# A change to a kernel

A Trainium2 kernel in raw Bass. Each change is traced through the code before it is run; then its result is given, and at the end why.

## The inputs

From the reference program:

~~~python
D_MODEL = 1024
BATCH = 1
SEQ = 1024
DEPTH = 1
CHUNK = 64
HEAD_DIM = 64
A_HEADS = 8
A_KV_HEADS = 2
A_GROUP = A_HEADS // A_KV_HEADS
A_WINDOW = 128
A_WIN_CHUNKS = A_WINDOW // CHUNK
REL_BUCKETS = 32
REL_MAX_DIST = 128
B_HEADS = 4
B_KEY_DIM = 64
B_VAL_DIM = 64
C_HEADS = 4
C_HEAD_DIM = 64
C_GROUPS = 2
C_STATE = 64
C_CONV = 4
D_HEADS = 4
D_QBLOCK = 128
N_BRANCH = 4
A_Q_W = A_HEADS * HEAD_DIM
A_KV_W = A_KV_HEADS * HEAD_DIM
B_K_W = B_HEADS * B_KEY_DIM
B_V_W = B_HEADS * B_VAL_DIM
C_INNER = C_HEADS * C_HEAD_DIM
C_BC_W = C_GROUPS * C_STATE
C_CONV_DIM = C_INNER + 2 * C_BC_W
D_W = D_HEADS * HEAD_DIM
IN_SPLITS = (A_Q_W, A_KV_W, A_KV_W, B_K_W, B_K_W, B_V_W, B_V_W, C_INNER, C_CONV_DIM, C_HEADS, D_W, D_W, D_W, D_HEADS, N_BRANCH * D_MODEL)
D_IN = sum(IN_SPLITS)
N_EXPERTS = 64
N_EXPERT_GROUPS = 8
TOPK_GROUPS = 4
TOP_K = 6
EXPERT_FF = 256
SHARED_FF = 256
ROUTED_SCALE = 2.5
MOE_BLOCK = 128
MOE_BLOCKS_PER_STEP = 8
DEEPNORM_ALPHA = (2.0 * DEPTH) ** 0.25
~~~

The reference program's inputs, by name, type and shape:

~~~text
x: float32 [1, 1024, 1024]
ln_in_g: float32 [1024]
ln_in_b: float32 [1024]
w_in: float32 [1, 1024, 7432]
a_sinks: float32 [1, 8]
rel_bias: float32 [32, 8]
b_lower_bounds: float32 [1, 256]
b_norm_w: float32 [1, 256]
c_conv_w: float32 [1, 4, 512]
c_conv_b: float32 [1, 512]
c_dt_bias: float32 [1, 4]
c_a_log: float32 [1, 4]
c_d_skip: float32 [1, 4]
c_norm_w: float32 [1, 256]
d_f_bias: float32 [1, 4]
w_br_a: float32 [1, 512, 1024]
w_br_b: float32 [1, 256, 1024]
w_br_c: float32 [1, 256, 1024]
w_br_d: float32 [1, 256, 1024]
w_out: float32 [1, 1024, 1024]
ln1_g: float32 [1, 1024]
ln1_b: float32 [1, 1024]
w_router: float32 [1, 1024, 64]
router_bias: float32 [1, 64]
w_exp_gate: float32 [1, 64, 1024, 256]
w_exp_up: float32 [1, 64, 1024, 256]
w_exp_down: float32 [1, 64, 256, 1024]
w_sh_gate: float32 [1, 1024, 256]
w_sh_up: float32 [1, 1024, 256]
w_sh_down: float32 [1, 256, 1024]
ln2_g: float32 [1, 1024]
ln2_b: float32 [1, 1024]
~~~

## The kernel

This version passes the check below. Parts that the changes do not touch are left out, as marked.

~~~python
from contextlib import ExitStack
import numpy as np
import concourse.bass as bass
from concourse import mybir
F32 = mybir.dt.float32
BF16 = mybir.dt.bfloat16
U32 = mybir.dt.uint32
I32 = mybir.dt.int32
ALU = mybir.AluOpType
ACT = mybir.ActivationFunctionType
AX = mybir.AxisListType
P = 128
D = 1024
T = 1024
KT = D // P
NT = T // P
HALF = 512
HD = 64
# ... lines 19 to 22 left out
NE, TOPK, GROUPS, TOPG = 64, 6, 8, 4
FF = 256
# ... lines 25 to 42 left out
R3 = R2 + 8192
WK = R3 + 6400
# ... lines 45 to 47 left out
class Slot:
    def __init__(self, pieces, units):
        self.pieces, self.units = pieces, units
def bcast(ap, shape):
    return ap.to_broadcast(shape)
def setup(nc, ctx, ins):
# ... lines 54 to 63 left out
    def release():
        nc.clear_and_free_semaphores(stage_sems)
        stage_sems.clear()
# ... lines 67 to 69 left out
    def region(at, *dims):
        n = int(np.prod(dims))
        assert at + n <= ARENA
        names = "abcd"[:len(dims)]
        ap = g.arena[:, at:at + n]
        if len(dims) == 1:
            return ap
        kw = {c: d for c, d in zip(names, dims)}
        return ap.rearrange(f"p ({' '.join(names)}) -> p {' '.join(names)}", **kw)
    g.region = region
    g.bank = ctx.enter_context(nc.psum_tensor("banks", [P, 8, HALF], F32))
# ... lines 81 to 89 left out
    g.cX = region(R3, 4, T + 3)
    g.zC = region(R3 + 4 * (T + 3), NT, 256)
# ... lines 92 to 94 left out
    g.ident = sb("ident", [P, P])
# ... lines 96 to 106 left out
    g.convw, g.convb = sb("convw", [P, 4, 4]), sb("convb", [P, 4])
# ... lines 108 to 117 left out
def plan_slots(g):
    w = g.ins["w_in"][0].rearrange("(k p) n -> p k n", p=P)
    S = []
    def slot(pieces, units):
        S.append(Slot(pieces=[(at, w[:, :, c:c + n]) for at, c, n in pieces], units=units))
# ... lines 123 to 128 left out
    def plain(dst):
        return lambda act, h, bank: [(dst[:, h * HALF:(h + 1) * HALF], bank)]
    def halves(dst, off):
        return lambda act, h, bank: [
            (dst[0:HD, 0, off + h * HALF:off + (h + 1) * HALF], bank[0:HD]),
            (dst[HD:P, 1, off + h * HALF:off + (h + 1) * HALF], bank[HD:P])]
    left, right = fm(plain(g.qA[:, 0, :])), fm(plain(g.qA[:, 1, :]), P)
    slot([(64 * i, AQ + 64 * c, 64) for i, c in enumerate((0, 4, 1, 5))], [left[0], right[0], left[1], right[1]])
# ... lines 137 to 140 left out
        both = bank[:, 0:2 * (P + 8)].rearrange("p (m n) -> p m n", m=2)
# ... lines 142 to 153 left out
    g.S = S
# ... lines 155 to 171 left out
    g.gates = g.nc.dram_tensor("gates", [4 * SPILLED, P, HALF], F32, kind="Internal").ap()
    g.spilled = g.keep("spilled")
def gate_slots(g, first, last):
    w = g.ins["w_in"][0].rearrange("(k p) n -> p k n", p=P)
    for q in range(first, last):
        jj, b = divmod(q, 4)
        c = GATE + b * D + jj * 256
        g.S.append(Slot(pieces=[(0, w[:, :, c:c + 256])],
                        units=[("fm", i * P, P, h, None) for i in range(2) for h in range(2)]))
def load_slot(g, sp, n):
    if n >= 2:
        sp.wait_ge(g.proj_ready, g.first_unit[n - 1])
    for at, src in g.S[n].pieces:
        sp.dma_start(g.wslot[n % 2][:, :, at:at + src.shape[2]], src).then_inc(g.w_loaded[n % 2], 16)
def slot_bytes(g, n):
    return 16 * sum(len(s.pieces) for s in g.S[n % 2:n + 1:2])
# ... lines 188 to 192 left out
def project_part(g, pe, u, q, banks):
    n, (kind, col, width, at, _) = g.U[u]
# ... lines 195 to 198 left out
    w, bank = g.wslot[n % 2], proj_bank(g, u, banks)
    if kind == "fm":
        mm = pe.matmul(bank[0:width], w[:, q, col:col + width], g.hT[:, q, at * HALF:(at + 1) * HALF],
# ... lines 202 to 212 left out
    n, (kind, col, width, at, place) = g.U[u]
    act.wait_ge(g.proj_ready, u + 1)
    bank = proj_bank(g, u, banks)
# ... lines 216 to 250 left out
def norm_in_and_project(g):
    nc, sem, bank = g.nc, g.sem, g.bank
# ... lines 253 to 279 left out
    with nc.Block() as block:
        @block.sync
        def _(sp):
# ... lines 283 to 287 left out
            loads = [
# ... lines 289 to 295 left out
                (g.convb[:], col(g.ins["c_conv_b"][0], 4))]
            for dst, src in loads:
                sp.dma_start(dst, src, allow_slow_non_contiguous=True).then_inc(g.params, 16)
            for i in range(4):
                sp.dma_start(g.convw[:, :, i], col(g.ins["c_conv_w"][0, i], 4), allow_slow_non_contiguous=True).then_inc(g.params, 16)
# ... lines 301 to 315 left out
        def _(pool):
            pool.memset(g.ident[:], 0.0).then_inc(zeroed, 1)
# ... lines 318 to 321 left out
            pool.affine_select(out=g.ident[:], in_=g.ident[:], compare_op=ALU.not_equal, fill=1.0, base=0,
# ... lines 323 to 355 left out
        def _(act):
# ... lines 357 to 361 left out
            def turned(h):
                for k in range(0, KT, 2):
                    i = h * KT + k
                    act.wait_ge(xT_ready, i + 1)
                    act.activation(g.hT[:, k, h * HALF:(h + 1) * HALF], bank[:, i % 4, :], ACT.Identity,
# ... lines 367 to 383 left out
        def _(dve):
            def statistics(h):
                for m in range(4 * h, 4 * h + 4):
                    dve.wait_ge(x_in[m], 16)
                    for i in range(2):
                        dve.bn_stats(stats[:, m, i, :], x[:, m, i * HALF:(i + 1) * HALF]).then_inc(stat_done, 1)
# ... lines 390 to 395 left out
            def normalize(h):
                now = slice(4 * h, 4 * h + 4)
# ... lines 398 to 400 left out
                for m in range(4 * h, 4 * h + 4):
                    dve.tensor_scalar(x[:, m, :], x[:, m, :], mv[:, m, 0:1], rstd[:, m:m + 1],
                                      ALU.subtract, ALU.mult).then_inc(x_normed, 1)
            def turned(h):
                for k in range(1, KT, 2):
                    i = h * KT + k
                    dve.wait_ge(xT_ready, i + 1)
                    dve.tensor_scalar(g.hT[:, k, h * HALF:(h + 1) * HALF], bank[:, i % 4, :],
# ... lines 409 to 417 left out
            dve.tensor_copy(g.relwide, bcast(g.relb[:].unsqueeze(2), [32, A_HEADS, P])).then_inc(rel_wide, 1)
# ... lines 419 to 423 left out
        def _(pe):
            def turn(h):
                pe.wait_ge(x_normed, 4 * (h + 1))
                for k in range(KT):
# ... lines 428 to 430 left out
                    for m in range(4):
                        mm = pe.transpose(bank[:, i % 4, m * P:(m + 1) * P],
                                          x[:, 4 * h + m, k * P:(k + 1) * P], g.ident[:])
# ... lines 434 to 454 left out
            for u in range(3, n_units):
                project_unit(g, pe, u, banks)
                if u == g.rows_unit + 1:
                    pe.wait_ge(g.proj_read, g.rows_unit)
                    for m in range(NT):
                        mm = pe.transpose(bank[0:8, m // 4, (m % 4) * P:(m % 4 + 1) * P], g.tok_rows[:, m, :],
                                          g.ident[:])
# ... lines 462 to 498 left out
def mix_a(g):
    nc, sem, bank = g.nc, g.sem, g.bank
# ... lines 501 to 506 left out
    staging = g.region(WK + 4864, HALF)
# ... lines 508 to 520 left out
    def tensor(pe):
# ... lines 522 to 527 left out
        def turn(u):
# ... lines 529 to 531 left out
            for h in range(2):
                for c in range(2):
                    mm = pe.transpose(bank[:, 2 + u % 2, (2 * h + c) * P:(2 * h + c + 1) * P],
                                      probs[u % 2][:, h, c * P:(c + 1) * P], g.ident[:])
# ... lines 536 to 549 left out
        def turn_y(m):
            pe.wait_ge(y_done, m + 1)
            for c in range(4):
                mm = pe.transpose(bank[:, 4 + m % 2, c * P:(c + 1) * P], y[:, c * P:(c + 1) * P], g.ident[:])
# ... lines 554 to 568 left out
    def vector(dve):
# ... lines 570 to 589 left out
        def norm(m):
# ... lines 591 to 598 left out
            dve.tensor_tensor(y.rearrange("p (h n) -> p h n", h=A_HEADS),
                              bank[:, 4 + m % 2, :].rearrange("p (h n) -> p h n", h=A_HEADS),
                              bcast(sumA[:, m].rearrange("p a b -> p (a b)").unsqueeze(2), [P, A_HEADS, HD]),
# ... lines 602 to 635 left out
def mix_b(g):
    nc, sem, bank = g.nc, g.sem, g.bank
# ... lines 638 to 641 left out
    at = WK + 2048
# ... lines 643 to 655 left out
    (lb0, lb1, lb2, lb3, sig, gate, keyed, floored, logged, scanned, cleared, gap, gap_min, gap_exp, kf, qg, qg_min,
     qg_exp, qz_done, expb_done, qdec_done, klast, kdec_done, att_ready, att_read, att_cut, kT_ready, kT_read, o_ready,
     o_read, u_ready, st_done, gt, silu1, silu2, sqd, ssd, sse, ssq, ssr, n1, yT_ready, yT_read) = [
        sem("b_" + n) for n in (
            "lb0 lb1 lb2 lb3 sig gate keyed floored logged scanned cleared gap gap_min gap_exp kf qg qg_min "
            "qg_exp qz expb qdec klast kdec att_ready att_read att_cut kT_ready kT_read o_ready "
            "o_read u_ready state gt silu1 silu2 sq ss sse ssq ssr n1 yT_ready yT_read").split()]
# ... lines 663 to 667 left out
    staging = ones_rows[:, 0:HALF]
    gates_from = g.first_unit[g.slots_c - GATES_B]
    beside = list(range(g.first_unit[g.slots_b], g.first_unit[g.slots_c]))
    def tile(ap, m):
        return ap[:, m * P:(m + 1) * P]
# ... lines 673 to 680 left out
    def gpsimd(pool):
# ... lines 682 to 692 left out
        for u in range(N):
# ... lines 694 to 698 left out
            pool.tensor_tensor(gapsb[u % 2], bcast(mids(j, m).unsqueeze(2), [P, NSUB, P]),
                               bcast(b.unsqueeze(1), [P, NSUB, P]), ALU.subtract).then_inc(gap, 1)
# ... lines 701 to 761 left out
    def vector(dve):
        dve.tensor_tensor(lb[:], g.lbB[:], g.lbB[:], ALU.subtract).then_inc(lb0, 1)
# ... lines 764 to 768 left out
        dve.tensor_tensor(lb[:], lb[:], lb[:], ALU.subtract).then_inc(lb2, 1)
# ... lines 770 to 787 left out
        def factors(u):
# ... lines 789 to 793 left out
            dve.tensor_tensor(qgap, b.rearrange("p (i s) -> p i s", i=NSUB),
                              bcast(mids(j, m).unsqueeze(2), [P, NSUB, SUB]), ALU.subtract).then_inc(qg, 1)
# ... lines 796 to 800 left out
            dve.tensor_tensor(gapsb[k], gapsb[k], bcast(kk.unsqueeze(1), [P, NSUB, P]), ALU.mult).then_inc(kf, 1)
# ... lines 802 to 808 left out
        for u in range(N):
# ... lines 810 to 822 left out
            for h in range(2):
                r = slice(h * HD, (h + 1) * HD)
# ... lines 825 to 845 left out
        for m in range(NT):
            o = o_all[:, m, :].rearrange("p (h n) -> p h n", h=4)
            dve.tensor_tensor(o, o, bcast(ss[:, m, :].unsqueeze(2), [P, 4, HD]), ALU.mult).then_inc(n1, 1)
    def tensor(pe):
        fill = filler(g, pe, g.slots_b, g.slots_c)
        fill(16)
        pe.wait_ge(g.a_yT_read, NT)
        pe.wait_ge(cleared, 5)
        def scores(u):
            if u >= 2:
                pe.wait_ge(att_read, u - 1)
            pe.wait_ge(kf, u + 1)
            pe.wait_ge(qz_done, 2 * u + 2)
            out = bank[:, u % 2, 0:256].rearrange("p (h n) -> p h n", h=2)
            for i in range(NSUB):
                s = slice(i * SUB, (i + 1) * SUB)
                mm = pe.matmul(out[0:s.stop, :, s], gapsb[u % 2][:, i, 0:s.stop], qz[u % 2][:, :, s],
                               start=True, stop=True)
            mm.then_inc(att_ready, 1)
        def turn_key(u):
            pe.wait_ge(kdec_done, u + 1)
            if u:
                pe.wait_ge(kT_read, u)
            pe.transpose(bank[:, 2, 0:P], kdec, g.ident[:]).then_inc(kT_ready, 1)
        def outputs(u):
            m, j = divmod(u, 2)
            if j == 0 and m >= 2:
                pe.wait_ge(o_read, m - 1)
            pe.wait_ge(qdec_done, u + 1)
            if u:
                pe.wait_ge(st_done, 2 * u)
            out = bank[:, 3 + m % 2, j * P:(j + 1) * P]
            pe.matmul(out, qdec, state[:, j].rearrange("p h n -> p (h n)"), start=True, stop=True,
                      skip_group_check=True)
            pe.wait_ge(att_cut, u + 1)
            for h in range(2):
                c = (2 * j + h) * HD
                mm = pe.matmul(out[:, h * HD:(h + 1) * HD], att[u % 2][:, h, :], g.igB[:, m, c:c + HD],
                               start=False, stop=True, skip_group_check=True)
            mm.then_inc(o_ready, 1)
        def state_sum(u):
            m, j = divmod(u, 2)
            pe.wait_ge(kT_read, u + 1)
            if u:
                pe.wait_ge(st_done, 2 * u)
            pe.matmul(bank[:, 5, 0:P], kdecT, g.igB[:, m, j * P:(j + 1) * P],
                      start=True, stop=True).then_inc(u_ready, 1)
        for u in range(N):
            fill(4)
            scores(u)
            turn_key(u)
            fill(1)
            state_sum(u)
            fill(3)
            outputs(u)
        fill(10)
        for m in range(NT):
            pe.wait_ge(n1, m + 1)
            if m >= 2:
                pe.wait_ge(yT_read, m - 1)
            for j in range(2):
                mm = pe.transpose(bank[:, m % 2, j * P:(j + 1) * P], o_all[:, m, j * P:(j + 1) * P], g.ident[:])
            mm.then_inc(yT_ready, 1)
            fill(1)
        fill()
    return mixer(sync, gpsimd, tensor, vector, scalar)
def mix_c(g):
    nc, sem, bank = g.nc, g.sem, g.bank
    xc = g.region(R2, 4, T)
    th = g.region(R2 + 4096, 4, T)
    cz = g.region(R2 + 4096, 2, T)
    o_all = g.region(YT0 + 8192, NT, 256)
    at = WK
    sp_rows, dec_rows, ab = g.region(at, T)[0:8], g.rows[:], g.region(at + 1024, T)[0:8]
    keep = g.region(at + 2048, T)[0:8]
    cols = g.region(at + 1024, NT, 2, 8)
    tm = g.region(at + 1152, 384)
    xdt, xdec = g.region(at + 1536, 256), g.region(at + 1792, 256)
    E = g.region(at + 2048, 4, P)
    att = g.region(at + 2560, 4, P)
    eb = g.region(at + 3072, 2, P)
# ... lines 927 to 938 stand in the diff
    z_all = g.region(R3 + 4 * (T + 3), 2048)
    gt_buf = g.region(R3, NT, 256)
    def tile(ap, m):
        return ap[:, m * P:(m + 1) * P]
    staging = g.region(WK + 4864, HALF)
    def sync(sp):
        spill_gates(g, sp, g.slots_c, g.slots_d, staging)
    def gpsimd(pool):
        pool.wait_ge(g.b_yT_read, NT)
        pool.wait_ge(g.spilled, 16 * 4 * (GATES_A + GATES_B))
        pool.memset(keep, 1.0).then_inc(s["keepd"], 1)
# ... lines 950 to 955 stand in the diff
        for m in range(NT):
            pool.wait_ge(s["tmr"], m + 1)
            if m:
                pool.wait_ge(s["yr"], m)
            pool.tensor_tensor(skip.rearrange("p (h n) -> p h n", h=4),
                               tm[:, 0:256].rearrange("p (h n) -> p h n", h=4),
                               bcast(g.dskip[:].unsqueeze(2), [P, 4, HD]), ALU.mult).then_inc(s["skip"], 1)
    def scalar(act):
        stage = stager(g, act, g.slots_c, g.slots_d, staging)
        act.activation(neglog[:], g.rowlog[:], ACT.Exp).then_inc(s["nl"], 1)
        act.wait_ge(s["z1"], 1)
        act.activation(ab, g.rows[:], ACT.Abs).then_inc(s["z2"], 1)
        act.wait_ge(s["z2"], 1)
        act.activation(ab, ab, ACT.Exp, scale=-1.0).then_inc(s["z2"], 1)
        act.wait_ge(s["z2"], 2)
        act.activation(ab, ab, ACT.Ln, bias=1.0).then_inc(s["z2"], 1)
        def tanh(i):
            act.wait_ge(s["conv"], 4 * (i + 1))
            act.activation(th[:, i, :], xc[:, i, :], ACT.Tanh).then_inc(s["tanh"], 1)
        stage(1)
        for i in range(3):
            tanh(i)
        stage(2)
        tanh(3)
        act.wait_ge(s["colsT"], 1)
        act.activation(cols[:, :, 0, :], bank[:, 5, 0:128].rearrange("p (m a r) -> p m a r", m=NT, a=2)[:, :, 0, :],
                       ACT.Copy).then_inc(s["colsr"], 1)
        act.activation(cols[:, :, 1, :], bank[:, 5, 0:128].rearrange("p (m a r) -> p m a r", m=NT, a=2)[:, :, 1, :],
                       ACT.Copy, scale=-1.0).then_inc(s["colsr"], 1)
        act.wait_ge(s["colsr"], 2)
        stage(4)
        for m in range(NT):
            act.wait_ge(s["tmT"], m + 1)
            if m:
                act.wait_ge(s["u"], m)
                act.wait_ge(s["skip"], m)
                act.wait_ge(s["xdt"], m)
            act.activation(tm, bank[:, 0, 0:384], ACT.Copy).then_inc(s["tmr"], 1)
            act.wait_ge(s["rowsb"], m + 1)
            if m:
                act.wait_ge(s["att"], m)
                act.wait_ge(s["xdec"], m)
            for h in range(4):
                act.activation(E[:, h, :], bank[:, 1, h * P:(h + 1) * P], ACT.Exp,
                               bias=cols[:, m, 1, h:h + 1]).then_inc(s["E"], 1)
            act.wait_ge(s["eb0"], m + 1)
            if m:
                act.wait_ge(s["cdec"], m)
                act.wait_ge(s["st"], 4 * m)
            act.activation(eb, bank[:, 2, 0:256].rearrange("p (r n) -> p r n", r=2), ACT.Exp).then_inc(s["eb"], 1)
            stage(m + 5)
        stage(NT + 5)
        act.activation(gt_buf, g.zC, ACT.Tanh, scale=0.5).then_inc(s["gt"], 1)
        act.wait_ge(s["sse"], 1)
        act.activation(ss[:], ss[:], ACT.Sqrt).then_inc(s["ssq"], 1)
        stage(NT + 6)
        for m in range(NT):
            act.wait_ge(s["yT"], m + 1)
            for j in range(2):
                ins = act.activation(tile(g.yT[:, 6 + j, :], m), bank[:, m % 2, j * P:(j + 1) * P], ACT.Copy,
                                     scale=g.normC[:, j:j + 1])
            ins.then_inc(s["yTr"], 1)
        stage()
    def vector(dve):
        dve.memset(neg_row, -1.0).then_inc(s["z0"], 1)
        dve.wait_ge(s["z0"], 1)
# ... lines 1022 to 1030 stand in the diff
            for t in range(1, 4):
                dve.wait_ge(s["conv"], 4 * i + t)
                dve.scalar_tensor_tensor(out=xc[:, i, :], in0=g.cX[:, i, t:t + T], scalar=g.convw[:, i, t:t + 1],
                                         in1=xc[:, i, :], op0=ALU.mult, op1=ALU.add).then_inc(s["conv"], 1)
        for i in range(3):
            convolve(i)
        dve.wait_ge(s["z1"], 1)
        dve.wait_ge(g.b_yT_read, NT)
        dve.wait_ge(s["z2"], 3)
        dve.scalar_tensor_tensor(out=sp_rows, in0=g.rows[:], scalar=0.0, in1=ab,
                                 op0=ALU.max, op1=ALU.add).then_inc(s["z3"], 1)
        dve.wait_ge(s["nl"], 1)
        dve.tensor_scalar(neglog[:], neglog[:], -1.0, None, ALU.mult).then_inc(s["z4"], 1)
        dve.wait_ge(s["z3"], 1)
        dve.wait_ge(s["z4"], 1)
        dve.tensor_scalar(dec_rows, sp_rows, neglog[:], None, ALU.mult).then_inc(s["rowsd"], 1)
# ... lines 1047 to 1055 stand in the diff
            dve.scalar_tensor_tensor(out=xc[:, i, :], in0=th[:, i, :], scalar=1.0, in1=xc[:, i, :],
                                     op0=ALU.add, op1=ALU.mult).then_inc(s["silu"], 1)
        dve.wait_ge(s["silu"], 4)
        dve.wait_ge(s["clear"], 2)
        for h in range(2):
            r = slice(h * HD, (h + 1) * HD)
            dve.tensor_copy(cz[r, h, :], xc[r, 3, :]).then_inc(s["cpad"], 1)
        for m in range(NT):
            dve.wait_ge(s["tmr"], m + 1)
            dve.wait_ge(s["colsr"], 2)
            if m:
                dve.wait_ge(s["y"], m)
            dve.tensor_tensor(xdt.rearrange("p (h n) -> p h n", h=4),
                              tm[:, 0:256].rearrange("p (h n) -> p h n", h=4),
                              bcast(cols[:, m, 0, 0:4].unsqueeze(2), [P, 4, HD]), ALU.mult).then_inc(s["xdt"], 1)
            dve.wait_ge(s["E"], 4 * (m + 1))
            dve.wait_ge(s["CB"], m + 1)
            dve.tensor_tensor(att.rearrange("p (a r) n -> p a r n", a=2),
                              E.rearrange("p (a r) n -> p a r n", a=2),
                              bcast(bank[:, 3, 0:256].rearrange("p (a n) -> p a n", a=2).unsqueeze(2),
                                    [P, 2, 2, P]), ALU.mult).then_inc(s["att"], 1)
            dve.wait_ge(s["eb"], m + 1)
            dve.tensor_tensor(cdec, eb, bcast(tile(xc[:, 3, :], m).unsqueeze(1), [P, 2, P]),
                              ALU.mult).then_inc(s["cdec"], 1)
            dve.wait_ge(s["xdt"], m + 1)
            if m:
                dve.wait_ge(s["u"], m)
            dve.tensor_tensor(xdec.rearrange("p (h n) -> p h n", h=4), xdt.rearrange("p (h n) -> p h n", h=4),
                              bcast(E[:, :, P - 1:P], [P, 4, HD]), ALU.mult).then_inc(s["xdec"], 1)
            dve.wait_ge(s["u"], m + 1)
            dve.wait_ge(s["y"], m + 1)
            for h in range(4):
                a, r = divmod(h, 2)
                q = slice(a * HD, (a + 1) * HD)
                dve.scalar_tensor_tensor(out=state[q, h, :], in0=state[q, h, :], scalar=eb[q, r, P - 1:P],
                                         in1=bank[q, 5, h * HD:(h + 1) * HD],
                                         op0=ALU.mult, op1=ALU.add).then_inc(s["st"], 1)
            dve.wait_ge(s["skip"], m + 1)
            dve.tensor_tensor(o_all[:, m, :], bank[:, 4, 0:256], skip, ALU.add).then_inc(s["yr"], 1)
        dve.wait_ge(s["gt"], 1)
        dve.scalar_tensor_tensor(out=gt_buf, in0=gt_buf, scalar=1.0, in1=g.zC,
                                 op0=ALU.add, op1=ALU.mult).then_inc(s["s1"], 1)
        dve.wait_ge(s["s1"], 1)
        dve.wait_ge(s["yr"], NT)
        dve.scalar_tensor_tensor(out=o_all, in0=o_all, scalar=0.5, in1=gt_buf,
                                 op0=ALU.mult, op1=ALU.mult).then_inc(s["s2"], 1)
        dve.wait_ge(s["s2"], 1)
        dve.tensor_tensor(gt_buf, o_all, o_all, ALU.mult).then_inc(s["sq"], 1)
        dve.wait_ge(s["sq"], 1)
        dve.tensor_reduce(ss[:].rearrange("p m h -> p (m h)"),
                          gt_buf.rearrange("p m (h n) -> p (m h) n", h=2), AX.X, ALU.add).then_inc(s["ss"], 1)
        dve.wait_ge(s["ss"], 1)
        dve.tensor_scalar(ss[:], ss[:], 1.0 / P, RMS_EPS, ALU.mult, ALU.add).then_inc(s["sse"], 1)
        dve.wait_ge(s["ssq"], 1)
        dve.reciprocal(ss[:], ss[:]).then_inc(s["ssr"], 1)
        dve.wait_ge(s["ssr"], 1)
        for m in range(NT):
            o = o_all[:, m, :].rearrange("p (h n) -> p h n", h=2)
            dve.tensor_tensor(o, o, bcast(ss[:, m, :].unsqueeze(2), [P, 2, P]), ALU.mult).then_inc(s["n1"], 1)
    def tensor(pe):
        fill = filler(g, pe, g.slots_c, g.slots_d)
        fill(22)
        pe.wait_ge(g.b_yT_read, NT)
        pe.wait_ge(s["summed"], 1)
        for m in range(NT):
            pe.transpose(bank[:, 5, 16 * m:16 * m + 8], tile(sp_rows, m), g.ident[0:8, 0:8])
# ... lines 1122 to 1128 stand in the diff
        for m in range(NT):
            if m:
                pe.wait_ge(s["tmr"], m)
            for i in range(3):
                mm = pe.transpose(bank[:, 0, i * P:(i + 1) * P], tile(xc[:, i, :], m), g.ident[:])
            mm.then_inc(s["tmT"], 1)
            if m:
                pe.wait_ge(s["E"], 4 * m)
# ... lines 1137 to 1149 stand in the diff
            if m:
                pe.wait_ge(s["att"], m)
            pe.matmul(bank[:, 3, 0:256], tile(xc[:, 2, :], m), cz[:, :, m * P:(m + 1) * P],
                      start=True, stop=True).then_inc(s["CB"], 1)
            fill(3)
            pe.wait_ge(s["cdec"], m + 1)
            if m:
                pe.wait_ge(s["st"], 4 * m)
                pe.wait_ge(s["yr"], m)
            else:
                pe.wait_ge(s["clear"], 1)
            y = bank[:, 4, 0:256].rearrange("p (h n) -> p h n", h=4)
            for r in range(2):
                pe.matmul(y[:, r::2, :], cdec[:, r, :], state[:, r::2, :],
                          start=(r == 0), stop=True, skip_group_check=True)
            pe.wait_ge(s["att"], m + 1)
            pe.wait_ge(s["xdt"], m + 1)
            for h in range(4):
                mm = pe.matmul(y[:, h, :], att[:, h, :], xdt[:, h * HD:(h + 1) * HD],
                               start=False, stop=True, skip_group_check=True)
            mm.then_inc(s["y"], 1)
            fill(3)
            pe.wait_ge(s["xdec"], m + 1)
            pe.matmul(bank[:, 5, 0:256], tm[:, 256:384], xdec, start=True, stop=True).then_inc(s["u"], 1)
        fill(20)
        for m in range(NT):
            pe.wait_ge(s["n1"], m + 1)
            if m >= 2:
                pe.wait_ge(s["yTr"], m - 1)
            for j in range(2):
                mm = pe.transpose(bank[:, m % 2, j * P:(j + 1) * P], o_all[:, m, j * P:(j + 1) * P], g.ident[:])
            mm.then_inc(s["yT"], 1)
            fill(1)
        fill()
    return mixer(sync, gpsimd, tensor, vector, scalar)
def mix_d(g):
    nc, sem, bank = g.nc, g.sem, g.bank
    N = 4 * NT
    probs = [g.region(WK + 1024 * i, T) for i in range(2)]
    probsT = [g.region(WK + 2048 + 1024 * i, NT, P) for i in range(2)]
    y = g.region(WK + 4096, 256)
    drop, qO = g.region(R2, T)[0:8], g.region(R2 + T, 2, T)
    mx, neg = g.sb("maxD", [P, NT, 4]), g.sb("negD", [P, NT, 4])
    den = g.sb("denD", [P, NT, 4])
    s = {n: sem("d_" + n) for n in
                           "drop odd ones S mx neg P pT pTr pv rd y yT yTr".split()}
    drop_in = sem("d_drop_in")
    def groups(i):
        return [range(a, min(a + 4, i + 1)) for a in range(0, i + 1, 4)]
    first_turn = [sum(len(groups(v // 4)) for v in range(u)) for u in range(N + 1)]
    staging = g.region(WK + 4864, HALF)
    def sync(sp):
        sp.wait_ge(s["drop"], 1)
        for h in range(4):
            at = HD if h % 2 == 0 else 0
            sp.dma_start(g.kD[at:at + 1, h // 2, h % 2, :], drop[4 + h:5 + h, :]).then_inc(drop_in, 16)
        spill_gates(g, sp, g.slots_d, g.slots_merge, staging)
    def gpsimd(pool):
        pool.wait_ge(g.c_yT_read, NT)
        pool.tensor_copy(qO[HD:P], g.qD[HD:P]).then_inc(s["odd"], 1)
        pool.memset(qO[0:HD], 0.0).then_inc(s["odd"], 1)
        pool.wait_ge(s["odd"], 2)
        pool.memset(qO[0:1], 1.0).then_inc(s["ones"], 1)
        pool.memset(g.qD[HD:HD + 1], 1.0).then_inc(s["ones"], 1)
    def tensor(pe):
        fill = filler(g, pe, g.slots_d, g.slots_merge)
        fill(10)
        pe.wait_ge(g.c_yT_read, NT)
        pe.wait_ge(s["ones"], 2)
        pe.wait_ge(drop_in, 64)
        def score(u):
            i, h = divmod(u, 4)
            if u >= 2:
                pe.wait_ge(s["P"], u - 1)
                pe.wait_ge(s["mx"], u - 1)
            for c in range(0, (i + 1) * P, HALF):
                n = min(HALF, (i + 1) * P - c)
                out = bank[:, 2 * (u % 2) + c // HALF, 0:n]
                q = (g.qD, qO)[h % 2]
                pe.matmul(out, q[:, h // 2, i * P:(i + 1) * P], g.kD[:, h // 2, h % 2, c:c + n],
# ... lines 1230 to 1233 left out
        def turn(u):
# ... lines 1235 to 1238 left out
            for c, tiles in enumerate(groups(i)):
# ... lines 1240 to 1244 left out
                for kt in tiles:
                    mm = pe.transpose(bank[:, 4, (kt % 4) * P:(kt % 4 + 1) * P],
                                      probs[u % 2][:, kt * P:(kt + 1) * P], g.ident[:])
# ... lines 1248 to 1257 left out
        def turn_y(i):
            pe.wait_ge(s["y"], i + 1)
            pe.wait_ge(s["pTr"], first_turn[min(4 * i + 6, N)])
            for c in range(2):
                mm = pe.transpose(bank[:, 4, c * P:(c + 1) * P], y[:, c * P:(c + 1) * P], g.ident[:])
# ... lines 1263 to 1276 left out
    def vector(dve):
# ... lines 1278 to 1294 left out
        def norm(i):
# ... lines 1296 to 1301 left out
            dve.tensor_tensor(y.rearrange("p (h n) -> p h n", h=4),
                              bank[:, 5, 0:256].rearrange("p (h n) -> p h n", h=4),
                              bcast(den[:, i].unsqueeze(2), [P, 4, HD]), ALU.mult).then_inc(s["y"], 1)
# ... lines 1305 to 1334 left out
def merge(g):
    nc, sem, bank = g.nc, g.sem, g.bank
    banks = (6, 7)
    N, S = len(g.gate_unit), 4 * SPILLED
# ... lines 1339 to 1341 left out
    sig = [g.region(WOUT + KT * D + HALF * i, HALF) for i in range(3)]
    tiles = [range(0, 4), range(4, 6), range(6, 8), range(8, 10)]
    s = {n: sem("m_" + n) for n in "wbr br sig prod sum".split()}
# ... lines 1345 to 1352 left out
    with nc.Block() as block:
# ... lines 1354 to 1370 left out
        def _(pe):
# ... lines 1372 to 1374 left out
            for p, v in enumerate(order):
# ... lines 1376 to 1382 left out
                for k in tiles[b]:
                    mm = pe.matmul(bank[:, 4 + p % 2, :], wbr[:, k, j * P:(j + 1) * P],
                                   g.yT[:, k, h * HALF:(h + 1) * HALF],
# ... lines 1386 to 1412 left out
        def _(pool):
            for p, v in enumerate(order):
                j, b, h = place(v)
                pool.wait_ge(s["prod"], p + 1)
                dst = merged[:, j, h * HALF:(h + 1) * HALF]
# ... lines 1418 to 1428 left out
def norm_and_route(g, w):
    nc, sem, bank = g.nc, g.sem, g.bank
# ... lines 1431 to 1438 left out
    at = LISTS
# ... lines 1440 to 1448 left out
    sel, rbias, iota64 = take(NE), take(NE), take(NE)
# ... lines 1450 to 1453 left out
    at = SHARED + 8704
    hid, hidT = take(FF), take(2, P)
    hot, hotg = take(TOPK, NE), take(TOPG, GROUPS)
    silu = take(FF)
    before, ones = take(P // 2).bitcast(BF16), take(P // 2).bitcast(BF16)
# ... lines 1459 to 1469 left out
    s = {n: sem("o_" + n) for n in (
        "w wout wr sum mix st ag ve sd rs xn b T0 Tr lg lgr gu si hid hT hTr dn base iota chain ch cnt pos "
        "made even late clear").split()}
# ... lines 1473 to 1515 left out
    def tensor(pe, lists, spread):
        def mix(m, h):
            if m:
                pe.wait_ge(s["sum"], m)
            for k in range(KT):
                if m == 0 and h == 0 and k == WOUT_K:
                    pe.wait_ge(s["wout"], 16 * (KT - WOUT_K))
                mm = pe.matmul(bank[:, h, :], merged[:, k, m * P:(m + 1) * P], wout[k][:, h * HALF:(h + 1) * HALF],
# ... lines 1524 to 1526 left out
        def turn(m):
# ... lines 1528 to 1530 left out
            for k in range(KT):
                mm = pe.transpose(bank[:, 2 + k // 4, (k % 4) * P:(k % 4 + 1) * P],
                                  base[:, m, k * P:(k + 1) * P], g.ident[:])
# ... lines 1534 to 1569 left out
        def turn_hidden(m):
            pe.wait_ge(s["hid"], m + 1)
            for k in range(2):
                mm = pe.transpose(bank[:, up_bank[m], k * P:(k + 1) * P], hid[:, k * P:(k + 1) * P], g.ident[:])
            mm.then_inc(s["hT"], 1)
        def down(m):
# ... lines 1576 to 1578 left out
            for h in range(2):
                for k in range(2):
                    mm = pe.matmul(bank[:, 6 + h, :], hidT[:, k, :], wdn[:, k, h * HALF:(h + 1) * HALF],
# ... lines 1582 to 1628 left out
    def vector(dve, select, index, spread, turned_first):
# ... lines 1630 to 1634 left out
        def norm(m):
# ... lines 1636 to 1641 left out
            for h in range(2):
                dve.bn_stats(stats[:, h, :], z[:, h * HALF:(h + 1) * HALF]).then_inc(s["st"], 1)
# ... lines 1644 to 1652 left out
            dve.scalar_tensor_tensor(out=z, in0=z, scalar=mv[:, 0:1], in1=g1,
                                     op0=ALU.subtract, op1=ALU.mult).then_inc(s["xn"], 1)
# ... lines 1655 to 1662 left out
        def hidden(m):
# ... lines 1664 to 1666 left out
            dve.tensor_tensor(hid, silu, bank[:, up_bank[m], FF:], ALU.mult).then_inc(s["hid"], 1)
        def choose(m):
            dve.wait_ge(s["lgr"], m + 1)
            then(dve.tensor_tensor(sel, scores[:, m, :], rbias, ALU.add))
            for a in range(GROUPS):
                ins = dve.max(top2[:, a, :], sel[:, a * 8:(a + 1) * 8])
# ... lines 1673 to 1677 left out
            then(dve.tensor_tensor(hotg, bcast(gidf[:, 0:TOPG].unsqueeze(2), [P, TOPG, GROUPS]),
                                   bcast(iota8.unsqueeze(1), [P, TOPG, GROUPS]), ALU.is_equal))
            then(dve.tensor_reduce(pen, hotg.rearrange("p k e -> p e k"), AX.X, ALU.add))
            then(dve.tensor_scalar(pen, pen, 1.0, -NEG, ALU.subtract, ALU.mult))
            then(dve.tensor_tensor(sel.rearrange("p (a e) -> p a e", a=GROUPS),
                                   sel.rearrange("p (a e) -> p a e", a=GROUPS),
                                   bcast(pen.unsqueeze(2), [P, GROUPS, 8]), ALU.add))
            then(dve.max(ttop, sel))
            then(dve.max_index(tidx[:], ttop, sel))
            then(dve.tensor_copy(tidf, tidx[:]))
            then(dve.tensor_tensor(hot, bcast(tidf[:, 0:TOPK].unsqueeze(2), [P, TOPK, NE]),
                                   bcast(iota64.unsqueeze(1), [P, TOPK, NE]), ALU.is_equal))
# ... lines 1690 to 1692 left out
        def weigh(m):
# ... lines 1694 to 1699 left out
            for k in range(3):
                then(dve.tensor_copy(g.values[:, m, :, 1, k], x))
                if k < 2:
                    then(dve.tensor_tensor(exact, x, g.values[:, m, :, 1, k], ALU.subtract))
# ... lines 1704 to 1718 left out
        blocks = g.ident[:].rearrange("p (b t) -> p b t", b=4)
# ... lines 1720 to 1725 left out
        every = bcast(tok1.unsqueeze(2), [P, NT, NE])
        then(dve.tensor_copy(g.values[:, :, :, 0, 0], every))
        then(dve.tensor_tensor(g.values[:, :, :, 0, 1], every, g.values[:, :, :, 0, 0], ALU.subtract))
# ... lines 1729 to 1767 left out
    def scalar(act):
# ... lines 1769 to 1783 left out
        def gate(m):
# ... lines 1785 to 1787 left out
            act.activation(silu, bank[:, up_bank[m], 0:FF], ACT.Silu).then_inc(s["si"], 1)
# ... lines 1789 to 1809 left out
    def gpsimd(pool, gather):
# ... lines 1811 to 1827 left out
        for k in range(4):
            pool.memset(w.x[k], 0.0).then_inc(s["clear"], 1)
        for m in range(NT):
            pool.wait_ge(h1_stored[m], 16)
        pool.wait_ge(s["clear"], 4)
# ... lines 1833 to 1837 left out
def overflow_tables(g, dve, part, then, tabled):
    ovhot = g.region(R1, 48, NE)
    over, ovend, ones, iota48 = g.over, g.ovend, g.ones64, g.iota48
    if part == 0:
# ... lines 1842 to 1844 left out
        then(dve.tensor_tensor(ovhot, bcast(iota48.unsqueeze(2), [P, 48, NE]),
                               bcast(ovend.unsqueeze(1), [P, 48, NE]), ALU.is_ge))
# ... lines 1847 to 1850 left out
    if part == 2:
        then(dve.tensor_scalar(g.idle, ovhot[:, :, NE - 1], 2.0 * T, None, ALU.mult))
        then(dve.tensor_tensor(ovhot, ovhot, bcast(over.unsqueeze(1), [P, 48, NE]), ALU.mult))
    if part == 3:
        then(dve.tensor_reduce(g.shift[:], ovhot, AX.X, ALU.add))
        then(dve.tensor_tensor(g.shift[:], iota48, g.shift[:], ALU.subtract))
# ... lines 1857 to 1864 left out
    at = RING[slot]
# ... lines 1866 to 1869 left out
def experts(g):
    nc, sem, bank = g.nc, g.sem, g.bank
# ... lines 1872 to 1874 left out
    names = "q lst list flag row part spread idx xT up silu hid hT hTr down ya yb to tables tabled places".split()
    s = {n: sem("e_" + n) for n in names}
    more = "places q lst list flag row part spread idx xT up silu hid hT hTr down ya yb to gathered stored free".split()
# ... lines 1878 to 1911 left out
    with nc.Block() as block:
# ... lines 1913 to 1997 left out
        def _(dve):
# ... lines 1999 to 2033 left out
            def hidden(i, c):
                dve.wait_ge(s["silu"], val(i, c) + 1)
                wait(dve, s["hT"], val(i, c))
                dve.tensor_tensor(w.hid, w.silu, bank[:, 2, FF:], ALU.mult).then_inc(s["hid"], 1)
            def result(i, c):
# ... lines 2039 to 2043 left out
                dve.tensor_scalar(w.y[c % 2][:, HALF:], bank[:, 5, :], g.weight[:, c % 4:c % 4 + 1], None,
# ... lines 2045 to 2076 left out
            with dve.Fori(0, picked[-1]) as o:
# ... lines 2078 to 2080 left out
                dve.wait_ge(v["silu"], o + 1)
                dve.tensor_tensor(w.hid, w.silu, bank[:, 2, FF:], ALU.mult).then_inc(v["hid"], 1)
# ... lines 2083 to 2087 left out
                dve.tensor_scalar(w.y[1][:, HALF:], bank[:, 5, :], g.weight[:, 1:2], None, ALU.mult).then_inc(v["yb"], 1)
# ... lines 2089 to 2104 left out
        def _(act):
            def gate(i, c):
                act.wait_ge(s["up"], val(i, c) + 1)
                wait(act, s["hid"], val(i, c))
                act.activation(w.silu, bank[:, 2, 0:FF], ACT.Silu).then_inc(s["silu"], 1)
# ... lines 2110 to 2113 left out
            def result(i, c):
# ... lines 2115 to 2119 left out
                act.activation(w.y[c % 2][:, 0:HALF], bank[:, 4, :], ACT.Copy,
# ... lines 2121 to 2129 left out
            with act.Fori(0, count[0]) as o:
                act.wait_ge(v["up"], o + 1)
                act.activation(w.silu, bank[:, 2, 0:FF], ACT.Silu).then_inc(v["silu"], 1)
# ... lines 2133 to 2137 left out
                act.activation(w.y[1][:, 0:HALF], bank[:, 4, :], ACT.Copy, scale=g.weight[:, 1:2]).then_inc(v["ya"], 1)
# ... lines 2139 to 2185 left out
def expert_work(g):
    at = [0]
# ... lines 2188 to 2197 left out
    w.silu, w.hid, w.hidT = g.region(LISTS + 2048, FF), g.region(LISTS + 2048 + FF, FF), take(2, P)
# ... lines 2199 to 2206 left out
def select_rows(g, dve, w, places, e):
    pos = g.pos[:, :, e:e + 1] if isinstance(e, int) else g.pos[:, :, bass.ds(e, 1)]
    return dve.tensor_tensor(w.q, bcast(places.unsqueeze(1), [P, NT, P]), bcast(pos, [P, NT, P]), ALU.is_equal)
# ... lines 2210 to 2244 left out
        mm = pe.matmul(g.bank[:, 2, :].rearrange("p (a f) -> p a f", a=2), xT[:, k, :], wgu[:, :, k, :],
                       start=(k == 0), stop=(k == KT - 1))
    return mm
def turn_hid(g, pe, hid):
    cols = hid.rearrange("p (n k) -> p k n", k=2)
    for k in range(2):
        mm = pe.transpose(g.bank[:, 3, k * P:(k + 1) * P], cols[:, k, :], g.ident[:])
    return mm
def down_products(g, pe, hidT, slot):
    _, wdn = expert_weights(g, slot)
    for h in range(2):
        for k in range(2):
            mm = pe.matmul(g.bank[:, 4 + h, :], hidT[:, k, :], wdn[:, k, h * HALF:(h + 1) * HALF],
# ... lines 2258 to 2261 left out
def finish(g):
# ... lines 2263 to 2269 left out
    s = {n: sem("f_" + n) for n in "st ag ve sd rs sh xn g2 b2".split()}
    sum_in = [sem(f"sum_in{m}") for m in range(NT)]
    out_done = [sem(f"out_done{i}") for i in range(3)]
    with nc.Block() as block:
# ... lines 2274 to 2283 left out
        def _(dve):
            def statistics(m):
                dve.wait_ge(sum_in[m], 16)
                for h in range(2):
                    dve.bn_stats(stats[:, m, h, :], z[:, m, h * HALF:(h + 1) * HALF]).then_inc(s["st"], 1)
# ... lines 2289 to 2366 left out
~~~

## The check

Each version is built for the chip and then run in the instruction-level simulator with its race detector on. The run must end, and the outputs must be finite and agree with the reference within bounds. A version can fail by a data race, a semaphore race, a deadlock, NaN or inf, wrong values, a read of memory that it has not written, or a refusal by the build. The simulator fills memory that was never written with NaN and refuses most reads of bytes that still belong to an earlier tile.

## Change 1, to the kernel above

~~~diff
--- before.py
+++ after.py
@@ -927,12 +927,15 @@
     cdec = g.region(at + 3328, 2, P)
     state = g.region(at + 3584, 4, HD)
     skip = g.region(at + 3840, 256)
-    sel, sel2 = g.region(at + 4096, 4, P)[0:8], g.region(at + 4608, 2, P)[0:8]
+    sel = g.region(at + 4096, 256).bitcast(BF16).rearrange("p (h n) -> p h n", h=4)
+    sel2 = g.region(at + 4352, P).bitcast(BF16).rearrange("p (h n) -> p h n", h=2)
+    third = (slice(0, 8), slice(32, 40), slice(64, 72))
+    pieces = g.region(R3, HALF).bitcast(BF16)
+    middle, left = g.region(R3 + HALF, HALF).bitcast(BF16)[0:8], g.region(R3 + 1027, T)[0:8]
     neglog = g.sb("neglog", [8, 1])
     neg_row = g.sb("neg_row", [8, 1])[:]
     ss = g.sb("ssC", [P, NT, 2])
-    g.sel_rows = sel
-    names = ("halved z0 z1 z2 z3 z4 nl rowsd keepd summed sel colsT colsr conv tanh silu cpad clear tmT tmr xdt "
+    names = ("z0 z1 z2 z3 z4 nl rowsd keepd summed split sel colsT colsr conv tanh silu cpad clear tmT tmr xdt "
              "rowsb eb0 CB E eb att cdec xdec y u st skip yr gt s1 s2 sq ss sse ssq ssr n1 yT yTr").split()
     s = {n: sem("c_" + n) for n in names}
     g.c_yT_read = s["yTr"]
@@ -950,6 +953,22 @@
         pool.wait_ge(s["keepd"], 1)
         pool.memset(keep[0:4, 0:T:P], 0.0).then_inc(s["keepd"], 1)
         pool.memset(state, 0.0).then_inc(s["clear"], 1)
+        pool.memset(sel[0:96], 0.0).then_inc(s["split"], 1)
+        pool.memset(sel2[0:96], 0.0).then_inc(s["split"], 1)
+        pool.wait_ge(s["conv"], 8)
+        pool.memset(pieces[0:96], 0.0).then_inc(s["split"], 1)
+        pool.wait_ge(s["summed"], 1)
+        pool.wait_ge(s["split"], 3)
+        pool.tensor_copy(pieces[third[0]], dec_rows).then_inc(s["split"], 1)
+        pool.wait_ge(s["split"], 4)
+        pool.tensor_tensor(left, dec_rows, pieces[third[0]], ALU.subtract).then_inc(s["split"], 1)
+        pool.wait_ge(s["split"], 5)
+        pool.tensor_copy(middle, left).then_inc(s["split"], 1)
+        pool.wait_ge(s["split"], 6)
+        pool.tensor_copy(pieces[third[1]], middle).then_inc(s["split"], 1)
+        pool.wait_ge(s["split"], 7)
+        pool.tensor_tensor(pieces[third[2]], left, middle, ALU.subtract).then_inc(s["split"], 1)
+        pool.wait_ge(s["split"], 8)
         pool.wait_ge(s["silu"], 3)
         pool.wait_ge(s["clear"], 1)
         pool.memset(cz, 0.0).then_inc(s["clear"], 1)
@@ -1022,9 +1041,9 @@
         dve.memset(neg_row[0:4], 1.0).then_inc(s["z0"], 1)
         dve.wait_ge(s["z0"], 2)
         dve.tensor_scalar(g.rows[:], g.rows[:], g.rowbias[:], neg_row, ALU.add, ALU.mult).then_inc(s["z1"], 1)
-        dve.tensor_scalar(g.convw[:], g.convw[:], 0.5, None, ALU.mult).then_inc(s["halved"], 1)
-        dve.tensor_scalar(g.convb[:], g.convb[:], 0.5, None, ALU.mult).then_inc(s["halved"], 1)
-        dve.wait_ge(s["halved"], 2)
+        dve.tensor_scalar(g.convw[:], g.convw[:], 0.5, None, ALU.mult).then_inc(s["z0"], 1)
+        dve.tensor_scalar(g.convb[:], g.convb[:], 0.5, None, ALU.mult).then_inc(s["z0"], 1)
+        dve.wait_ge(s["z0"], 4)
         def convolve(i):
             dve.tensor_scalar(xc[:, i, :], g.cX[:, i, 0:T], g.convw[:, i, 0:1], g.convb[:, i:i + 1],
                               ALU.mult, ALU.add).then_inc(s["conv"], 1)
@@ -1047,9 +1066,11 @@
         dve.wait_ge(s["rowsd"], 1)
         dve.wait_ge(s["keepd"], 2)
         dve.tensor_tensor_scan(dec_rows, keep, dec_rows, 0.0, ALU.mult, ALU.add).then_inc(s["summed"], 1)
-        dve.tensor_copy(sel, bcast(g.ident[0:8, 0:4].unsqueeze(2), [8, 4, P])).then_inc(s["sel"], 1)
-        dve.tensor_copy(sel2[:, :, 0:HD], bcast(g.ident[0:8, 0:2].unsqueeze(2), [8, 2, HD])).then_inc(s["sel"], 1)
-        dve.tensor_copy(sel2[:, :, HD:P], bcast(g.ident[0:8, 2:4].unsqueeze(2), [8, 2, HD])).then_inc(s["sel"], 1)
+        dve.wait_ge(s["split"], 2)
+        for r in third:
+            dve.tensor_copy(sel[r], bcast(g.ident[0:8, 0:4].unsqueeze(2), [8, 4, P])).then_inc(s["sel"], 1)
+            dve.tensor_copy(sel2[r, :, 0:HD], bcast(g.ident[0:8, 0:2].unsqueeze(2), [8, 2, HD])).then_inc(s["sel"], 1)
+            dve.tensor_copy(sel2[r, :, HD:P], bcast(g.ident[0:8, 2:4].unsqueeze(2), [8, 2, HD])).then_inc(s["sel"], 1)
         convolve(3)
         for i in range(4):
             dve.wait_ge(s["tanh"], i + 1)
@@ -1122,7 +1143,8 @@
             mm = pe.transpose(bank[:, 5, 16 * m + 8:16 * m + 16], tile(dec_rows, m), g.ident[0:8, 0:8])
         mm.then_inc(s["colsT"], 1)
         fill(14)
-        pe.wait_ge(s["sel"], 3)
+        pe.wait_ge(s["sel"], 9)
+        pe.wait_ge(s["split"], 8)
         pe.wait_ge(s["colsr"], 2)
         pe.wait_ge(s["silu"], 4)
         pe.wait_ge(s["cpad"], 2)
@@ -1137,13 +1159,13 @@
             pe.matmul(bank[:, 1, :], g.ident16[:], bcast(g.neg_below[:].unsqueeze(1), [P, 4, P]),
                       start=True, stop=True, skip_group_check=True)
             for h in range(4):
-                mm = pe.matmul(bank[:, 1, h * P:(h + 1) * P], sel[:, h, :], tile(dec_rows, m),
+                mm = pe.matmul(bank[:, 1, h * P:(h + 1) * P], sel[0:96, h, :], tile(pieces, m)[0:96],
                                start=False, stop=True, skip_group_check=True)
             mm.then_inc(s["rowsb"], 1)
             if m:
                 pe.wait_ge(s["eb"], m)
             for r in range(2):
-                mm = pe.matmul(bank[:, 2, r * P:(r + 1) * P], sel2[:, r, :], tile(dec_rows, m),
+                mm = pe.matmul(bank[:, 2, r * P:(r + 1) * P], sel2[0:96, r, :], tile(pieces, m)[0:96],
                                start=True, stop=True)
             mm.then_inc(s["eb0"], 1)
             fill(2)
~~~

### Trace

1. The hunks in order.
   - Buffers: `sel` becomes bf16 [P,4,128] at WK+4096 and `sel2` bf16 [P,2,128] at WK+4352. New are `third`, `pieces` (bf16 [P,1024] at R3), `middle` (bf16 [8,1024] at R3+512) and `left` (fp32 [8,1024] at R3+1027). `g.sel_rows` goes. Semaphore `halved` goes and `split` comes.
   - gpsimd: three memsets and five split instructions, all incrementing `split`, with waits on `conv` 8, `summed` 1 and `split` 3 to 8.
   - vector, first: the two halvings count on `z0`, and the wait becomes `z0` 4.
   - vector, second: wait `split` 2, then nine copies into `sel`/`sel2` instead of three.
   - tensor, first: wait `sel` 9 and `split` 8.
   - tensor, second: matmuls into banks 1 and 2 take `sel[0:96]`, `sel2[0:96]` and `tile(pieces, m)[0:96]`.

2. Sizes. 256 fp32 words are 512 bf16 = 4×128, ending at WK+4352. `sel2` is 128 words = 256 bf16 = 2×128, ending at WK+4480. Below them `skip` ends at WK+4096; above, `staging` starts at WK+4864. `pieces` covers R3..R3+512, `middle` R3+512..R3+1024, `left` R3+1027..R3+2051. None of the new buffers overlaps another.

3. `pieces`, `middle` and `left` lie in `g.cX`, whose row of channel i begins at R3+1027·i. Thus `pieces` and `middle` sit in channel 0 and `left` is the first 1024 words of channel 1. Are those channels still to be read? `convolve(i)` makes one increment for tap 0 and three for taps 1 to 3, so `conv` is 4 after channel 0 and 8 after channel 1. The tap-3 increment of channel 1 follows its earlier taps through `dve.wait_ge(s["conv"], 4 * i + t)`. Channel 2 begins at R3+2054, past `left`'s end at 2051. `pool.wait_ge(s["conv"], 8)` stands before the first pool write there, so the reads are complete.

4. The later owner of the same bytes is `gt_buf = g.region(R3, NT, 256)`, R3..R3+2048, written by `act.activation(gt_buf, g.zC, ACT.Tanh, scale=0.5)`. Could it overwrite `pieces` while the tensor engine reads? In its last trip (m=7) act executes `act.wait_ge(s["eb0"], m + 1)`, that is 8. That increment sits on the final `sel2` matmul of m=7, the last reader of `pieces`. The Trainium skill's page on TensorE says matmuls complete in program order, so the bank 1 reads are done too. The pool's use of `left` and `middle` ended at `split` 8, which the tensor engine waited for before m=0. The chain pool, tensor, act is unbroken.

5. The `split` count on the pool: `sel` memset 1, `sel2` memset 2, `pieces` memset 3, first piece 4, `left` 5, `middle` 6, second piece 7, third piece 8. Each consumer waits for its producer:
   - the first piece waits 3 and `summed` 1;
   - `left` waits 4 because it reads the first piece;
   - `middle` waits 5;
   - the second piece waits 6;
   - the third waits 7 and reads `left` and `middle`.

   All increments come from one engine. The Trainium skill's page on GPSIMD warns that consecutive pool instructions do not order the cores; the semaphore waits between dependent ones meet that, including the moves from partitions 0:8 to 32:40 and 64:72.

6. DVE's `dve.wait_ge(s["split"], 2)`: can the third increment stand in for the second? The `pieces` memset is later on the same strict-FIFO pool queue, so 2 cannot be reached before both selector memsets have signalled. The memsets before the DVE copies are therefore ordered. The pool earlier waited `g.b_yT_read` and `g.spilled`, so the old tenants of WK are gone.

7. Is there a cycle? The pool's keep memsets (`keepd` 2), state clear and two selector memsets come before its `conv` wait. DVE does `convolve(0..2)` without the pool, waits `z2` 3 from act, `keepd` 2, scans into `summed`, then needs `split` 2, already independent of `summed`. The pool resumes on `summed`, reaches `split` 8, then waits `silu` 3, which DVE gives after `tanh`; DVE waits `clear` 2 only after all four silu instructions. The tensor engine's `split` 8 depends on nothing it issues later: `summed` needs no matmul of the chunk loop. Each wait has an earlier source.

8. `z0`: two memsets give 2, and `dve.wait_ge(s["z0"], 2)` stands before the halvings, which make 4. The wait at 1 and the wait at 2 are met before increments 3 and 4 issue. The total number of semaphores in `names` is unchanged.

9. Never-written bytes: the matmuls read partitions 0 to 95. `sel[0:96]`, `sel2[0:96]` and `pieces[0:96]` are all zeroed; rows 0:8, 32:40 and 64:72 are then overwritten over all 1024 columns, and the selectors over both halves (0:64 and 64:128). The gap rows give 0×0, not NaN. `sel` ends at 3 loops × 3 copies = 9, matching `pe.wait_ge(s["sel"], 9)`; `split` 8 covers the pieces.

10. Values. The sum hi + mid + lo is formed within one matmul and lands in fp32 PSUM: each selector third repeats the same 0/1 rows, so `sel[0:96,h,:]` picks row h of every piece. Hi rounds to bf16, `left` is the fp32 remainder, `middle` its bf16 rounding, and the third is the next remainder; about 24 bits survive, near fp32. Rows 4 to 7 meet zero weights. In bank 1 the `ident16` matmul with `start=True` still opens the group, and the head matmuls add with `start=False`; bank 2 still uses `start=True` per pair, with no later accumulation.

11. Legality. Both matmul operands are bf16, 96 partitions from partition 0, 128 columns, output within one bank. Every partition start is 0, 32 or 64. The two pool subtractions have both inputs at partition 0, and DVE's copies have one SBUF input, so no two-input quadrant mismatch arises. GpSimd touches only SBUF. The narrow writes land in SBUF, not PSUM. The skill does not say whether a pool copy may start its output in another quadrant than its input; its GPSIMD page does discuss instructions reading partitions another core wrote, and the DVE page's held model allows differing starts there. `middle` at R3+512 words and `left` at R3+1027 words are aligned to their elements.

12. `g.sel_rows` is removed; no printed line reads it, and the left-out lines cannot be judged.

13. Weighing: no race, missing initialization, count error or value error was found. The riskiest new access is `pieces` and `left` over live `cX` and later `gt_buf`; `pool.wait_ge(s["conv"], 8)` closes the first side and `act.wait_ge(s["eb0"], m + 1)` the second. What remains is a small chance of a builder refusal over the pool's cross-quadrant writes or an unseen use of `g.sel_rows`. The forecast is a pass.

Verdict before the run: it passes the check (chance of passing: 85 in 100).

### Result

The version passed the check. It also gave the right result on a Trainium2 chip.

## Why change 1 passed

A near version failed with a data race:

~~~text
RaceCondition: Serialization hazard (Pool instruction with Q7 core 0 writing SBUF partitions 32-47 then Pool instruction with Q7 core 2 writing SBUF partitions 32-47): the earlier instruction is Pool instruction #94 and engine Pool is only synchronized with Pool instructions through #93 when the current instruction issues; two Q7 cores both reading, or both writing, the same 16 SBUF partitions at the same time can corrupt data and hang the Pool engine (seen on trn2 hardware). Make the Pool engine wait for the earlier instruction's completion before it issues the current one.
Earlier instruction:
[cut]
~~~

From that version to this one:

~~~diff
--- before.py
+++ after.py
@@ -967,5 +967,7 @@
         pool.wait_ge(s["split"], 6)
         pool.tensor_copy(pieces[third[1]], middle).then_inc(s["split"], 1)
+        pool.wait_ge(s["split"], 7)
         pool.tensor_tensor(pieces[third[2]], left, middle, ALU.subtract).then_inc(s["split"], 1)
+        pool.wait_ge(s["split"], 8)
         pool.wait_ge(s["silu"], 3)
         pool.wait_ge(s["clear"], 1)
~~~

The delicate place is the shared partitions of consecutive Pool instructions, not their bytes. `pool.tensor_copy(pieces[third[1]], middle)` starts its output at partition 32, so its rows 32 to 39 are written by Q7 core 0. `pool.memset(cz, 0.0)` starts at 0 and covers all 128 partitions, so core 2 writes 32 to 47. The two buffers differ, yet two cores then write the same 16 partitions.

In the near version the last wait on `split` was 6, met by `pool.tensor_copy(middle, left)`. The waits on `silu` 3 and `clear` 1 do not count the copy to 32:40. The message fits: core 0 then core 2 on partitions 32-47, earlier instruction #94, Pool synchronized only through #93. The pair is likely that copy and the `cz` memset, since the subtraction between them writes 64:72 through core 0.

`pool.wait_ge(s["split"], 7)` completes the copy before anything later issues. `pool.wait_ge(s["split"], 8)` completes the subtraction, whose core 0 writes in 64 to 79 would meet core 4 of the memset. Either wait alone was not run. The rule comes from the message. The earlier memset of `pieces[0:96]`, whose core 2 wrote 32-47, is ordered before the copy by the wait on `split` 3.

The trace in hindsight. The forecast was right. Step 5 decided it, with each `split` value tied to its producer and the moves to 32:40 and 64:72 covered by waits. It looked only at dependent instructions, though. It never set `pool.memset(cz, 0.0)` against the writes at partitions 32 and 64, and so gave the Pool's own wait on `split` 8 no purpose. Step 13 named the overlap with `cX` and `gt_buf` as the riskiest access, which is soundly closed but is not where the near version broke.

The result settles step 11's doubt: the build accepts these Pool copies into another quadrant. Step 12 rested on left-out lines for `g.sel_rows`; the pass shows that nothing there needed it.

To carry over. When Pool instructions are added whose operands start at partition 32 or 64, count the Q7 cores from each start, and check that a completion wait or an explicit drain separates them from the next Pool instruction that reads where they read, or writes where they write, the same 16 partitions through another core, even in an unrelated buffer.
